# Reordering of the start-up: x normalisation, vector-row transpose, first weight splits and a Pool memset

A Trainium2 kernel in raw Bass, reviewed for correctness before it was run.

## The reference

~~~python
import jax, jax.numpy as jnp
from jax import lax
import numpy as np
D_MODEL = 1024
BATCH = 1
SEQ = 256
DEPTH = 2
DEC_BATCH = 8
DEC_SEQ = 4
PAST_LEN = 2048
PAGE_SIZE = 128
N_A_LAYERS = (DEPTH + 1) // 2
N_B_LAYERS = DEPTH // 2
N_VRES = max(N_B_LAYERS - 1, 0)
CHUNK = 128
A_WIDTH = 2 * D_MODEL
A_GROUPS = 8
A_GROUP_DIM = A_WIDTH // A_GROUPS
HEAD_DIM = 64
N_HEADS = D_MODEL // HEAD_DIM
LORA_W = 64
LORA_A = 64
LORA_V = 32
LORA_G = 160
D_FF = 2816
N_EXPERTS = 8
TOP_K = 2
RMS_EPS = 1e-6
LN_EPS = 1e-5
GN_EPS = 64e-5
kernel_name = "gmlp_chunk_rwkv7_hybrid_step"
def _rmsnorm(x, g):
    xf = x.astype(jnp.float32)
    y = xf * lax.rsqrt(jnp.mean(xf * xf, axis=-1, keepdims=True) + RMS_EPS)
    return (y * g.astype(jnp.float32)).astype(x.dtype)
def _layernorm(x, g, b):
    xf = x.astype(jnp.float32)
    xc = xf - jnp.mean(xf, axis=-1, keepdims=True)
    y = xc * lax.rsqrt(jnp.mean(xc * xc, axis=-1, keepdims=True) + LN_EPS)
    return (y * g.astype(jnp.float32) + b.astype(jnp.float32)).astype(x.dtype)
def _chunk_sgu_mix(h, w_in, b_in, ln_g, ln_b, w_s, b_s, w_out):
    bsz, t, _ = h.shape
    L = min(t, CHUNK)
    n_chunks = t // L
    z = jax.nn.gelu(h @ w_in + b_in, approximate=False)
    u, v = jnp.split(z, 2, axis=-1)
    v = _layernorm(v, ln_g, ln_b)
    mask = jnp.tril(jnp.ones((L, L), dtype=bool))
    w_c = jnp.where(mask, w_s[:, :L, :L], 0).astype(v.dtype)
    vc = v.reshape(bsz, n_chunks, L, A_GROUPS, A_GROUP_DIM)
    mixed = jnp.einsum("gts,bcsgd->bctgd", w_c, vc) + b_s[:, :L].T[:, :, None].astype(v.dtype)
    out = u * mixed.reshape(bsz, t, A_WIDTH)
    return out @ w_out, v
def _wkv7_scan(r, decay, k, v, kk, alpha, s0):
    def step(s, inp):
        r_t, w_t, k_t, v_t, kk_t, a_t = inp
        s_kk = jnp.einsum("bhij,bhj->bhi", s, kk_t)
        s = (s * w_t[:, :, None, :]
             - s_kk[..., None] * (kk_t * a_t)[:, :, None, :]
             + v_t[..., None] * k_t[:, :, None, :])
        y = jnp.einsum("bhij,bhj->bhi", s, r_t)
        return s, y
    xs = tuple(jnp.swapaxes(z, 0, 1) for z in (r, decay, k, v, kk, alpha))
    s_last, ys = lax.scan(step, s0, xs)
    return jnp.swapaxes(ys, 0, 1), s_last
def _rwkv7_mix(h, shift0, wkv0, v_first, vres, mu, w_rkv, w0, w1, w2, a0, a1, a2,
               g1, g2, k_k, k_a, r_k, lnx_g, lnx_b, w_out):
    bsz, t, _ = h.shape
    h_prev = jnp.concatenate([shift0[:, None, :].astype(h.dtype), h[:, :-1]], axis=1)
    xx = h_prev - h
    mixed = h[None] + xx[None] * mu[:, None, None, :]
    r, k, v = jnp.einsum("sbtd,sde->sbte", mixed[:3], w_rkv)
    xv, xw, xa, xg = mixed[2], mixed[3], mixed[4], mixed[5]
    w_log = -jax.nn.softplus(-(w0 + jnp.tanh(xw @ w1) @ w2)) - 0.5
    decay = jnp.exp(-jnp.exp(w_log.astype(jnp.float32)))
    if vres is None:
        v_first = v
    else:
        v0, v1, v2 = vres
        v = v + (v_first - v) * jax.nn.sigmoid(v0 + (xv @ v1) @ v2)
    alpha = jax.nn.sigmoid(a0 + (xa @ a1) @ a2)
    g = jax.nn.sigmoid(xg @ g1) @ g2
    def heads(z):
        return z.reshape(bsz, t, N_HEADS, HEAD_DIM).astype(jnp.float32)
    kk = heads(k * k_k)
    kk = kk / jnp.maximum(jnp.sqrt(jnp.sum(kk * kk, axis=-1, keepdims=True)), 1e-12)
    k = k * (1 + (alpha - 1) * k_a)
    rh, kh, vh, ah, wh = heads(r), heads(k), heads(v), heads(alpha), heads(decay)
    y, s_last = _wkv7_scan(rh, wh, kh, vh, kk, ah, wkv0.astype(jnp.float32))
    yc = y - jnp.mean(y, axis=-1, keepdims=True)
    y = yc * lax.rsqrt(jnp.mean(yc * yc, axis=-1, keepdims=True) + GN_EPS)
    y = y.reshape(bsz, t, D_MODEL) * lnx_g.astype(jnp.float32) + lnx_b.astype(jnp.float32)
    bonus = jnp.sum(rh * kh * r_k.astype(jnp.float32), axis=-1, keepdims=True) * vh
    y = (y + bonus.reshape(bsz, t, D_MODEL)).astype(h.dtype)
    out = (y * g) @ w_out
    return out, h[:, -1].astype(shift0.dtype), s_last.astype(wkv0.dtype), v_first
def _swiglu(h, wg, wu, wd):
    return (jax.nn.silu(h @ wg) * (h @ wu)) @ wd
def _moe(h, router, wg, wu, wd):
    shp = h.shape
    xt = h.reshape(-1, D_MODEL)
    logits = (xt @ router).astype(jnp.float32)
    top_v, top_i = lax.top_k(logits, TOP_K)
    top_w = jax.nn.softmax(top_v, axis=-1)
    gates = jnp.sum(jax.nn.one_hot(top_i, N_EXPERTS, dtype=jnp.float32) * top_w[..., None],
                    axis=1).astype(h.dtype)
    y = jnp.zeros_like(xt)
    for e in range(N_EXPERTS):
        y = y + gates[:, e:e + 1] * _swiglu(xt, wg[e], wu[e], wd[e])
    return y.reshape(shp)
def _trunk(x, shift_in, wkv_in, p):
    chunk_v, shift_out, wkv_out = [], [], []
    v_first = None
    for i in range(DEPTH):
        j = i // 2
        h = _rmsnorm(x, p["norm_mix_g"][i])
        if i % 2 == 0:
            y, v_rows = _chunk_sgu_mix(h, p["a_w_in"][j], p["a_b_in"][j], p["a_ln_g"][j],
                                       p["a_ln_b"][j], p["a_w_s"][j], p["a_b_s"][j],
                                       p["a_w_out"][j])
            chunk_v.append(v_rows)
        else:
            vres = None if j == 0 else (p["b_v0"][j - 1], p["b_v1"][j - 1], p["b_v2"][j - 1])
            y, s_row, s_wkv, v_first = _rwkv7_mix(
                h, shift_in[j], wkv_in[j], v_first, vres, p["b_mu"][j], p["b_w_rkv"][j],
                p["b_w0"][j], p["b_w1"][j], p["b_w2"][j], p["b_a0"][j], p["b_a1"][j],
                p["b_a2"][j], p["b_g1"][j], p["b_g2"][j], p["b_k_k"][j], p["b_k_a"][j],
                p["b_r_k"][j], p["b_lnx_g"][j], p["b_lnx_b"][j], p["b_w_out"][j])
            shift_out.append(s_row)
            wkv_out.append(s_wkv)
        x = x + y
        h = _rmsnorm(x, p["norm_ffn_g"][i])
        if i % 2 == 0:
            x = x + _swiglu(h, p["f_w_gate"][j], p["f_w_up"][j], p["f_w_down"][j])
        else:
            x = x + _moe(h, p["m_router"][j], p["m_w_gate"][j], p["m_w_up"][j], p["m_w_down"][j])
    return _rmsnorm(x, p["norm_out_g"]), chunk_v, shift_out, wkv_out
def setup_inputs(seed: int = 0) -> dict:
    key = jax.random.key(seed)
    ks = iter(jax.random.split(key, 64))
    D = D_MODEL
    def nrm(shape, scale):
        return jax.random.normal(next(ks), shape, jnp.float32) * scale
    def uni(shape, lo, hi):
        return jax.random.uniform(next(ks), shape, jnp.float32, lo, hi)
    return {
        "x_prompt": nrm((BATCH, SEQ, D), 1.0),
        "x_sample": nrm((DEC_BATCH, DEC_SEQ, D), 1.0),
        "state_shift": nrm((N_B_LAYERS, DEC_BATCH, D), 1.0),
        "state_wkv": nrm((N_B_LAYERS, DEC_BATCH, N_HEADS, HEAD_DIM, HEAD_DIM), 0.3),
        "norm_mix_g": 1.0 + nrm((DEPTH, D), 0.02),
        "norm_ffn_g": 1.0 + nrm((DEPTH, D), 0.02),
        "norm_out_g": 1.0 + nrm((D,), 0.02),
        "a_w_in": nrm((N_A_LAYERS, D, 2 * A_WIDTH), D ** -0.5),
        "a_b_in": nrm((N_A_LAYERS, 2 * A_WIDTH), 0.02),
        "a_ln_g": 1.0 + nrm((N_A_LAYERS, A_WIDTH), 0.02),
        "a_ln_b": nrm((N_A_LAYERS, A_WIDTH), 0.02),
        "a_w_s": nrm((N_A_LAYERS, A_GROUPS, CHUNK, CHUNK), 0.5 * CHUNK ** -0.5),
        "a_b_s": 1.0 + nrm((N_A_LAYERS, A_GROUPS, CHUNK), 0.1),
        "a_w_out": nrm((N_A_LAYERS, A_WIDTH, D), A_WIDTH ** -0.5),
        "b_mu": uni((N_B_LAYERS, 6, D), 0.0, 1.0),
        "b_w_rkv": nrm((N_B_LAYERS, 3, D, D), D ** -0.5),
        "b_w0": uni((N_B_LAYERS, D), -6.0, -1.0),
        "b_w1": nrm((N_B_LAYERS, D, LORA_W), D ** -0.5),
        "b_w2": nrm((N_B_LAYERS, LORA_W, D), 0.5 * LORA_W ** -0.5),
        "b_a0": nrm((N_B_LAYERS, D), 0.1),
        "b_a1": nrm((N_B_LAYERS, D, LORA_A), D ** -0.5),
        "b_a2": nrm((N_B_LAYERS, LORA_A, D), 0.5 * LORA_A ** -0.5),
        "b_v0": 1.0 + nrm((N_VRES, D), 0.1),
        "b_v1": nrm((N_VRES, D, LORA_V), D ** -0.5),
        "b_v2": nrm((N_VRES, LORA_V, D), 0.5 * LORA_V ** -0.5),
        "b_g1": nrm((N_B_LAYERS, D, LORA_G), D ** -0.5),
        "b_g2": nrm((N_B_LAYERS, LORA_G, D), LORA_G ** -0.5),
        "b_k_k": 0.85 + nrm((N_B_LAYERS, D), 0.02),
        "b_k_a": 1.0 + nrm((N_B_LAYERS, D), 0.02),
        "b_r_k": nrm((N_B_LAYERS, N_HEADS, HEAD_DIM), 0.1),
        "b_lnx_g": 1.0 + nrm((N_B_LAYERS, D), 0.02),
        "b_lnx_b": nrm((N_B_LAYERS, D), 0.02),
        "b_w_out": nrm((N_B_LAYERS, D, D), D ** -0.5),
        "f_w_gate": nrm((N_A_LAYERS, D, D_FF), D ** -0.5),
        "f_w_up": nrm((N_A_LAYERS, D, D_FF), D ** -0.5),
        "f_w_down": nrm((N_A_LAYERS, D_FF, D), D_FF ** -0.5),
        "m_router": nrm((N_B_LAYERS, D, N_EXPERTS), D ** -0.5),
        "m_w_gate": nrm((N_B_LAYERS, N_EXPERTS, D, D_FF), D ** -0.5),
        "m_w_up": nrm((N_B_LAYERS, N_EXPERTS, D, D_FF), D ** -0.5),
        "m_w_down": nrm((N_B_LAYERS, N_EXPERTS, D_FF, D), D_FF ** -0.5),
    }
def reference(x_prompt, x_sample, state_shift, state_wkv, norm_mix_g, norm_ffn_g, norm_out_g,
              a_w_in, a_b_in, a_ln_g, a_ln_b, a_w_s, a_b_s, a_w_out,
              b_mu, b_w_rkv, b_w0, b_w1, b_w2, b_a0, b_a1, b_a2, b_v0, b_v1, b_v2,
              b_g1, b_g2, b_k_k, b_k_a, b_r_k, b_lnx_g, b_lnx_b, b_w_out,
              f_w_gate, f_w_up, f_w_down, m_router, m_w_gate, m_w_up, m_w_down):
    p = dict(norm_mix_g=norm_mix_g, norm_ffn_g=norm_ffn_g, norm_out_g=norm_out_g,
             a_w_in=a_w_in, a_b_in=a_b_in, a_ln_g=a_ln_g, a_ln_b=a_ln_b, a_w_s=a_w_s,
             a_b_s=a_b_s, a_w_out=a_w_out, b_mu=b_mu, b_w_rkv=b_w_rkv, b_w0=b_w0, b_w1=b_w1,
             b_w2=b_w2, b_a0=b_a0, b_a1=b_a1, b_a2=b_a2, b_v0=b_v0, b_v1=b_v1, b_v2=b_v2,
             b_g1=b_g1, b_g2=b_g2, b_k_k=b_k_k, b_k_a=b_k_a, b_r_k=b_r_k, b_lnx_g=b_lnx_g,
             b_lnx_b=b_lnx_b, b_w_out=b_w_out, f_w_gate=f_w_gate, f_w_up=f_w_up,
             f_w_down=f_w_down, m_router=m_router, m_w_gate=m_w_gate, m_w_up=m_w_up,
             m_w_down=m_w_down)
    shift_zero = jnp.zeros((N_B_LAYERS, BATCH, D_MODEL), state_shift.dtype)
    wkv_zero = jnp.zeros((N_B_LAYERS, BATCH, N_HEADS, HEAD_DIM, HEAD_DIM), state_wkv.dtype)
    y_prompt, _, shift_p, wkv_p = _trunk(x_prompt, shift_zero, wkv_zero, p)
    y_sample, chunk_v_s, shift_s, wkv_s = _trunk(x_sample, state_shift, state_wkv, p)
    chunk_v_sample = jnp.stack(chunk_v_s)
    shift_prompt = jnp.stack(shift_p)
    wkv_prompt = jnp.stack(wkv_p)
    shift_sample = jnp.stack(shift_s)
    wkv_sample = jnp.stack(wkv_s)
    return (y_prompt, y_sample, chunk_v_sample, shift_prompt, wkv_prompt, shift_sample, wkv_sample)
_drawn_inputs = setup_inputs
def setup_inputs(seed=0):
    import zlib
    import numpy as np
    out = dict(_drawn_inputs(seed))
    spreads = {}
    factors = {'norm_out_g': 20.319,
     'a_ln_g': 7.74,
     'a_ln_b': 7.889,
     'b_lnx_g': 8.532,
     'b_lnx_b': 18.253,
     'b_k_k': 3.043}
    for name, (base, spread) in spreads.items():
        noise = np.random.default_rng([zlib.crc32(name.encode()), seed]).standard_normal(out[name].shape)
        drawn = base * np.exp(spread * noise) if base else spread * noise
        out[name] = __import__('jax').numpy.asarray(drawn.astype(out[name].dtype))
    for name, factor in factors.items():
        out[name] = (out[name] * factor).astype(out[name].dtype)
    return out
~~~

## The kernel before

This version passed the check below.

Parts that the change does not touch are left out, as marked.

~~~python
from contextlib import ExitStack
import concourse.bass as bass
from concourse import mybir
ALU = mybir.AluOpType
ACT = mybir.ActivationFunctionType
AX_X = mybir.AxisListType.X
F32 = mybir.dt.float32
F32R = mybir.dt.float32r
I32 = mybir.dt.int32
U32 = mybir.dt.uint32
P = 128
D, DC = 1024, 8
NP_, NB, NS = 256, 8, 4
SMP = NB * NS
T = NP_ + SMP
TILES = ((0, 128), (128, 128), (256, 32))
AW, AC = 2048, 16
G = 8
FF, FC = 2816, 22
H, HD = 16, 64
LW, LG = 64, 160
E_, CAP = 8, 96
CH = 64
RMS_EPS, LN_EPS, GN_EPS = 1e-6, 1e-5, 64e-5
DECAY = 0.6065306597126334
LEVELS = (1, 2, 4, 8, 16, 32)
SLOT = 2048
RING = 4
MRING = 8
ARENA = 49328
FRING = 3
HRING = 3
EPIECES = 33
ALL = E_ * EPIECES
def trunk_kernel(nc, a, out):
    with ExitStack() as ctx:
        def sb(name, shape, dt=F32):
            return ctx.enter_context(nc.sbuf_tensor(name, shape, dt))
        def sem(name):
            return ctx.enter_context(nc.semaphore(name))
        banks = [ctx.enter_context(nc.psum_tensor(f"bank{i}", [P, 512], F32)) for i in range(8)]
        xT = sb("xT", [P, DC, T])
        vec = sb("vec", [P, 256])
        vecrows = sb("vecrows", [P, 2, P])
        ident = sb("ident", [P, P])
        ones = sb("ones", [P, P])
        halves = sb("halves", [P, P])
        roots = sb("roots", [P, 2 * T])
# ... lines 49 to 52 left out
        with nc.sbuf_tensor("arena", [P, ARENA], F32) as arena:
            pass
        with ExitStack() as ff:
            def sbf(name, shape, dt=F32R):
                return ff.enter_context(nc.sbuf_tensor(name, shape, dt))
# ... lines 58 to 64 left out
        with ExitStack() as first:
            def sba(name, shape, dt=F32R):
                return first.enter_context(nc.sbuf_tensor(name, shape, dt))
            lowW = [sba(f"lowW{i}", [P, SLOT]) for i in range(RING)]
            inH, inL = sba("inH", [P, DC, T]), sba("inL", [P, DC, T])
            inW01 = [sba(f"inW{i}", [P, 1024]) for i in range(2)]
            onesR = sba("onesR", [P, P])
            sba("skip_a", [P, 128], F32)
            vH, vL = sba("vH", [P, AC, T]), sba("vL", [P, AC, T])
# ... lines 74 to 76 left out
        with ExitStack() as second:
            def sbb(name, shape, dt=F32R):
                return second.enter_context(nc.sbuf_tensor(name, shape, dt))
# ... lines 80 to 85 left out
        with ExitStack() as third:
            third.enter_context(nc.sbuf_tensor("skip_f", [P, 19712], F32))
            vP = third.enter_context(nc.sbuf_tensor("vP", [P, AC, T], F32))
        with ExitStack() as fourth:
            def sbd(name, shape, dt=F32R):
                return fourth.enter_context(nc.sbuf_tensor(name, shape, dt))
# ... lines 92 to 99 left out
        with ExitStack() as fifth:
            def sbe(name, shape, dt=F32R):
                return fifth.enter_context(nc.sbuf_tensor(name, shape, dt))
# ... lines 103 to 112 left out
        with nc.sbuf_tensor("ytk", [P, 3, 2, D], F32) as ytk:
# ... lines 114 to 126 left out
        Dh = nc.dram_tensor("token_rows", (T, D), F32, kind="Internal").ap()
        Dy = nc.dram_tensor("expert_rows", (E_ * CAP + 1, D), F32, kind="Internal").ap()
# ... lines 129 to 135 left out
        B = [RING * SLOT + DC * T * k for k in range(10)]
        TOK = B[9] + DC * T
        CHN = TOK + 9 * D
        VEC_ROWS = [("norm_mix_g", 16), ("norm_ffn_g", 16), ("norm_out_g", 8), ("a_b_in", 32),
# ... lines 140 to 145 left out
        VEC_N = at
        def vcol(name, c):
            return vec[:, col[name] + c:col[name] + c + 1]
        hT = tokens(B[0])
        uT = tokens(B[3], AC)
# ... lines 151 to 169 left out
        QR = view(B[4], 2 * DC * T, "p (c r t) -> p c r t", c=DC, r=2)
# ... lines 171 to 184 left out
        MS = view(0, RING * SLOT, "p (s i h t) -> p s i h t", s=4, i=2, h=H)
        KL, BL, KA, BA = range(4)
        XT = view(B[0], 2 * D, "p (i h t) -> p i h t", i=2, h=H)
        X = view(B[0] + 2048, D, "p (h t) -> p h t", h=H)
# ... lines 189 to 218 left out
        SB = slice(SMP, 2 * SMP)
# ... lines 220 to 248 left out
        LAST = E_ - 1
        psel = eview(rbase + 368, 48, "p (i k e) -> p i k e", i=3, k=2)
        tsel = eview(rbase + 416, 48, "p (i k e) -> p i k e", i=3, k=2)
        S = {}
        for name in """const pool_order vec_in x_in wsS_in vec_ready tr_ready xt_ready sq_ready
            norm_sum rms_ready rinv_ready h_ready f_hi f_lo f_xh f_xl bias_lo sq_sum gr_ready ws_tr ws_copied ws_masked z_ready gelu_done
            v_tr v_evac v_aggr std_ready v_rstd v_norm mix_ready mix_done ao_ready ffg_ready ffu_ready
            sg_ready hf_ready fd_ready masks end_tr end_rows shift_out xx_ready mx_ready
# ... lines 257 to 266 left out
        W_LO, X_HI, X_LO = 40, AC, DC + AC
# ... lines 268 to 281 left out
        for q in range(11):
            for w, name in ((w_g, "ffg_ready"), (w_u, "ffu_ready")):
                piece([(lambda s: fring[:, s, :].rearrange("p (k n) -> p k n", k=DC), w[:, :, 256 * q:256 * q + 256])],
                      "f_lo", W_LO + 2 * q + (name == "ffu_ready") + 1)
        w_d = a["f_w_down"][0].rearrange("(k p) n -> p k n", p=P)
        for c in range(DC):
            for hf in range(2):
                piece([(lambda s: fring[:, s, 0:11 * P].rearrange("p (k n) -> p k n", k=11),
                        w_d[:, 11 * hf:11 * hf + 11, P * c:P * c + P])], "f_lo", W_LO + 22 + 2 * c + hf + 1)
        piece([(lambda s: slot(s, "p (k n) -> p k n", n=DC * P, k=DC)[:, :, 0:LW], a["b_w1"][0].rearrange("(k p) n -> p k n", p=P)),
               (lambda s: slot(s, "p (k n) -> p k n", n=DC * P, k=DC)[:, :, LW:P], a["b_a1"][0].rearrange("(k p) n -> p k n", p=P))],
# ... lines 293 to 313 left out
        F_GU, FPIECES = 24, 38
        KV, KV_HI, KV_XH, KV_XL = 65, 78, 46, 54
        KV_AT = (0, 1, 2, 0, 1, 2, 0, 1, 3, 0, 2, 3)
        KV_FREE = (0, 0, 0, 2, 4, 6, 8, 10, 0, 14, 12, 18)
        ROW_XH, ROW_XL = KV_XH + 3 * DC, KV_XL + 3 * DC
# ... lines 319 to 322 left out
        def norm_pe(k, sq):
            nc.tensor.wait_ge(S["sq_sum"], (DC - 2) * k)
            nc.tensor.matmul(banks[6][:, 0:T], ones[:, :], sq[:, 0, :], start=True, stop=False)
            nc.tensor.wait_ge(S["sq_ready"], DC * k)
            nc.tensor.matmul(banks[6][:, 0:T], ones[:, :], sq[:, DC - 1, :], start=False, stop=True) \
                .then_inc(S["norm_sum"], 1)
        def norm_add(k, sq):
# ... lines 330 to 349 left out
        def norm_dve(k, gain, dst):
            nc.vector.wait_ge(S["rinv_ready"], k)
            for c in range(DC):
                nc.vector.scalar_tensor_tensor(
                    out=dst[:, c, :], in0=xT[:, c, :], scalar=vec[:, gain + c:gain + c + 1],
                    in1=rinv[:, :], op0=ALU.mult, op1=ALU.mult).then_inc(S["h_ready"], 1)
        steps = [("score", 0, 0), ("score", 0, 1), ("xt0", 0, 0), ("score", 0, 2), ("score", 0, 3), ("xt0", 0, 1),
# ... lines 357 to 367 left out
        QS_WITH = {("t1", 1, 2): 0, ("t1", 1, 3): 2, ("t1", 1, 5): 4, ("w1", 0): 6}
# ... lines 369 to 388 left out
        Q_PE = ("q_score", "q_x0", "q_t1", "q_x2", "q_s0", "q_qs", "q_w1", "q_u", "q_y", "q_st")
        Q_ACT = {"q_x0": "q_x0c", "q_t1": "q_t1c", "q_s0": "q_s0c", "q_w1": "q_w1c", "q_u": "q_uc", "q_st": "q_so"}
        Q_DVE = {"q_xt0": "q_xt0d", "q_x2": "q_x2c", "q_y": "q_yc"}
# ... lines 392 to 443 left out
        SILU_AT = (2, 6, 10, 14, 18, 21)
        MULT_AT = (4, 8, 12, 16, 20, 22)
        HID_AT = (6, 10, 14, 18, 21, 23)
        TRANSPOSE_AT = (5, 9, 13, 17, 20, 22)
        R_AT = (0, 1, 2, 3, 6, 7, 0, 1)
        BON = (2, 3, 0, 1, 2, 3, 6, 7)
        GATE_AT = (0, 4, 8, 12, 16, 20)
        UP_AT = (2, 6, 10, 14, 18, 21)
        ADD_AT = (14, 17, 20, 23, 26, 29)
        ROWS_AT = (5, 6, 7, 0, 1, 3)
        FIRST_AT = (2, 6, 7, 5)
# ... lines 455 to 460 left out
        def vec_rows(eng, lo, hi):
            at = 0
            for name, n in VEC_ROWS:
# ... lines 464 to 469 left out
                if lo <= at < hi:
                    eng.dma_start(vecrows[at % P:at % P + n, at // P, :], flat).then_inc(S["vec2_in" if lo else "vec_in"], 16)
                at += n
        block = ctx.enter_context(nc.Block())
# ... lines 474 to 573 left out
        def _(pool):
            g = nc.gpsimd
            count = [0]
            def step(ins):
                count[0] += 1
                ins.then_inc(S["pool_order"], 1)
                pool.wait_ge(S["pool_order"], count[0])
            step(g.memset(ident[:, :], 0.0))
            g.affine_select(out=ident[:, :], in_=ident[:, :], compare_op=ALU.not_equal, fill=1.0, base=0,
                            pattern=[[-1, P]], channel_multiplier=1).then_inc(S["const"], 1)
            g.memset(ones[:, :], 1.0).then_inc(S["const"], 1)
            g.memset(eps[:, 0:1], RMS_EPS).then_inc(S["const"], 1)
            g.memset(eps[:, 1:2], LN_EPS).then_inc(S["const"], 1)
            g.memset(eps[:, 2:3], GN_EPS).then_inc(S["const"], 1)
            step(g.memset(halves[:, :], 0.0))
            g.memset(halves[0:64, 0:64], 1.0).then_inc(S["const"], 1)
            g.memset(halves[64:128, 64:128], 1.0).then_inc(S["const"], 1)
            pool.wait_ge(S["const"], 7)
            step(g.memset(wsS, 0.0))
            pool.wait_ge(S["x_in"], 1)
            pool.wait_ge(S["x_sq"], 2)
            g.memset(vtok[:, 2, :], 0.0).then_inc(S["ws_masked"], 1)
            pool.wait_ge(S["ws_copied"], 2)
            g.affine_select(out=wsT, in_=wsT, compare_op=ALU.is_ge, fill=0.0, base=0,
                            pattern=[[0, G], [1, P]], channel_multiplier=-1).then_inc(S["ws_masked"], 1)
            pool.wait_ge(S["ws_masked"], 2)
            for b in range(NB):
                pool.dma_start(wsS[NS * b:NS * b + NS, :, NS * b:NS * b + NS],
                               wsT[0:NS, :, 0:NS]).then_inc(S["wsS_in"], 16)
            step(g.memset(lvlW, 0.0))
            for l, m in enumerate(LEVELS):
                xs = lvlW[:, l, 0, :].rearrange("p (n k s) -> p n k s", k=2, s=m)[:, :, 0, :]
                xt = lvlW[:, l, 1, :].rearrange("p (n k s) -> p n k s", k=2, s=m)[:, :, 1, :]
                n = P // (2 * m)
                step(g.memset(xs, 1.0))
                step(g.memset(xt, 1.0))
                step(g.affine_select(out=xs, in_=xs, compare_op=ALU.is_ge, fill=0.0, base=-m,
                                     pattern=[[-2 * m, n], [0, m]], channel_multiplier=1))
                step(g.affine_select(out=xs, in_=xs, compare_op=ALU.is_ge, fill=0.0, base=2 * m - 1,
                                     pattern=[[2 * m, n], [0, m]], channel_multiplier=-1))
                step(g.affine_select(out=xt, in_=xt, compare_op=ALU.is_ge, fill=0.0, base=0,
                                     pattern=[[-2 * m, n], [0, m]], channel_multiplier=1))
                step(g.affine_select(out=xt, in_=xt, compare_op=ALU.is_ge, fill=0.0, base=m - 1,
# ... lines 617 to 632 left out
            step(g.tensor_tensor(lvl, lvlW[:, :, :, 0:64], lvlW[:, :, :, 64:128], ALU.add))
            step(g.tensor_tensor(id64, ident[:, 0:64], ident[:, 64:128], ALU.add))
            bm = bmask[0:SMP]
            step(g.memset(bm, 1.0))
# ... lines 637 to 647 left out
            pool.wait_ge(landed[WA % RING], arrival[WA])
            mu_wa = vec[:, col["b_mu"] + 24:col["b_mu"] + 40].rearrange("p (i k) -> p k i", i=2)
            pool.wait_ge(S["ffu_ready"], FC)
            g.tensor_tensor(wa_mu.rearrange("p k (i n) -> p k i n", i=2), wa.rearrange("p k (i n) -> p k i n", i=2),
# ... lines 652 to 704 left out
            pool.wait_ge(S["rows_in"], 64)
            pool.wait_ge(S["vec_ready"], 2)
            gain3 = vec[:, col["norm_ffn_g"] + 8:col["norm_ffn_g"] + 16]
            g.tensor_tensor(router, router, bc(gain3, 2, [P, DC, E_]), ALU.mult).then_inc(S["r_const"], 1)
            step(g.memset(yS[0:1, :], 0.0))
# ... lines 710 to 758 left out
            e_round(0)
            pool.wait_ge(S["r_most"], 2)
            with pool.If(pool.value_load(most_i[0:1, 0:1], min_val=0, max_val=T) > CAP):
                for rd in (1, 2):
                    pool.wait_ge(S["c_add"], 6 * rd + 6)
                    e_round(rd)
        @block.scalar
        def _(act):
            vec_rows(act, 0, P)
            act.wait_ge(S["const"], 7)
            nc.scalar.activation(rt[:, 0:1], eps[:, 0:1], ACT.Sqrt)
            for i, (_, n) in enumerate(TILES):
                if i == 1:
                    act.wait_ge(landed[RING + 1], 16)
                    nc.scalar.activation(xsq[:, 1, :], xtok[:, 1, :], ACT.Square, accum_out=xstat[:, 0, 1:2]).then_inc(S["x_in"], 1)
                    act.wait_ge(S["x_in"], 1)
                else:
                    act.wait_ge(S["x_sq"], i // 2 + 1)
                nc.scalar.activation(xstat[0:n, 1, i:i + 1], xstat[0:n, 0, i:i + 1], ACT.Sqrt, bias=eps[0:n, 0:1],
                                     scale=1.0 / D).then_inc(S["std_ready"], 1)
            nc.scalar.activation(rt[:, 1:2], eps[:, 0:1], ACT.Gelu)
            act.wait_ge(S["vec_ready"], 1)
            def a_raw(n):
                return slot((n // 2) % RING, "p (k n) -> p k n", k=DC)[:, :, P * (n % 2):P * (n % 2) + P]
            def a_w_high(n):
                if n % 2 == 0:
                    act.wait_ge(landed[(n // 2) % RING], arrival[n // 2])
                if n >= 3:
                    act.wait_ge(S["z_ready"], n - 2)
                nc.scalar.activation(inW[n % 3], a_raw(n), ACT.Copy).then_inc(S["f_hi"], 1)
            def o_w_high(c):
                act.wait_ge(landed[c % RING], arrival[16 + c])
                if c == 0:
                    act.wait_ge(S["tr_ready"], 2 * DC + 2)
                elif c < 3:
                    act.wait_ge(S["z_ready"], 32)
                else:
                    act.wait_ge(S["ao_ready"], c - 2)
                nc.scalar.activation(outW[c % 3], slot(c % RING, "p (k n) -> p k n", k=AC), ACT.Copy) \
                    .then_inc(S["f_hi"], 1)
            nc.scalar.activation(onesR[:, :], ones[:, :], ACT.Copy)
            a_w_high(0)
            a_w_high(1)
            for c in range(DC):
                act.wait_ge(S["tr_ready"], c + 2)
                nc.scalar.activation(inH[:, c, :], banks[c][:, 0:T], ACT.Copy, scale=vcol("norm_mix_g", c)) \
                    .then_inc(S["h_ready"], 1)
            a_w_high(2)
            for g_ in range(32):
                act.wait_ge(S["z_ready"], g_ + 1)
                c = (g_ + 16) % 32
                dst = uT[:, c, :] if c < 16 else vT[:, c - 16, :]
                if g_ == 28:
                    act.wait_ge(S["v_norm"], 3)
                    nc.scalar.activation(bsH[:, :, :], bsB, ACT.Copy).then_inc(S["std_ready"], 1)
                nc.scalar.activation(dst, banks[g_ % 4][:, 0:T], ACT.Gelu,
                                     bias=vcol("a_b_in", c)).then_inc(S["gelu_done"], 1)
                if g_ + 3 < 32:
                    a_w_high(g_ + 3)
                if g_ == 29:
                    o_w_high(0)
                if g_ == 20:
                    act.wait_ge(S["v_aggr"], 3)
                    for i, (_, n) in enumerate(TILES):
                        nc.scalar.activation(lnrs[0:n, i, 0:1], lnmv[0:n, i, 1:2], ACT.Sqrt,
                                             bias=eps[0:n, 1:2]).then_inc(S["std_ready"], 1)
            def f_w_high(n):
                act.wait_ge(landed[(F_GU + n) % RING], arrival[F_GU + n])
                if n < FRING:
                    act.wait_ge(S["mix_done"], AC)
# ... lines 829 to 1179 left out
                    act.wait_ge(S["r_chain"], r_first + i + 1)
                    act.wait_ge(S["o_next"], 9 + i)
                    s_.activation(ytk[0:n, i, 0, 0:512], ytk[0:n, i, 0, 0:512], ACT.Copy, scale=ost[0:n, 2, i:i + 1]) \
                        .then_inc(S["h_act"], 1)
        @block.vector
        def _(dve):
            v = nc.vector
            def x_square(i):
                n = TILES[i][1]
                v.scalar_tensor_tensor(out=xsq[0:n, i, :], in0=xtok[0:n, i, :], scalar=1.0, in1=xtok[0:n, i, :],
                                       op0=ALU.mult, op1=ALU.mult, accum_out=xstat[0:n, 0, i:i + 1]) \
                    .then_inc(S["x_sq"], 1)
            def x_scale(i):
                n = TILES[i][1]
                dve.wait_ge(S["std_ready"], i + 1)
                v.reciprocal(xstat[0:n, 2, i:i + 1], xstat[0:n, 1, i:i + 1]).then_inc(S["x_scaled"], 1)
                dve.wait_ge(S["x_scaled"], 2 * i + 1)
                v.tensor_scalar(xnrow[0:n, i, :], xtok[0:n, i, :], xstat[0:n, 2, i:i + 1], None, ALU.mult) \
                    .then_inc(S["x_scaled"], 1)
            dve.wait_ge(landed[RING], 16)
            x_square(0)
            dve.wait_ge(landed[RING + 2], 16)
            x_square(2)
            x_scale(0)
            dve.wait_ge(S["tr_ready"], 1)
            v.tensor_copy(vec[:, 0:P], banks[7][:, 0:P]).then_inc(S["vec_ready"], 1)
            dve.wait_ge(landed[RING + 1], 16)
            x_scale(1)
            x_scale(2)
            def a_w_low(n):
                dve.wait_ge(S["f_hi"], n + 1)
                raw = slot((n // 2) % RING, "p (k n) -> p k n", k=DC)[:, :, P * (n % 2):P * (n % 2) + P]
                low = lowW[(n // 2) % RING].rearrange("p (k n) -> p k n", k=DC)[:, :, P * (n % 2):P * (n % 2) + P]
                v.tensor_tensor(low, raw, inW[n % 3].bitcast(F32), ALU.subtract).then_inc(S["f_lo"], 1)
            def o_w_low(c):
                dve.wait_ge(S["f_hi"], 32 + c + 1)
                raw = slot(c % RING, "p (k n) -> p k n", k=AC)
                low = lowW[c % RING].rearrange("p (k n) -> p k n", k=AC)
                v.tensor_tensor(low, raw, outW[c % 3].bitcast(F32), ALU.subtract).then_inc(S["f_lo"], 1)
            def v_evacuate(q):
                tb = (4, 5, 7)
                dve.wait_ge(S["v_tr"], q + 1)
                if q == 0:
                    dve.wait_ge(S["ws_masked"], 1)
                for i, (_, n) in enumerate(TILES):
                    v.tensor_copy(vtok[0:n, i, 512 * q:512 * q + 512], banks[tb[i]][0:n, :])
                    v.bn_stats(lnst[0:n, i, q, :], banks[tb[i]][0:n, :]).then_inc(S["v_evac"], 1)
            def v_scale(i):
                n = TILES[i][1]
                dve.wait_ge(S["rows_in"], 64)
                v.scalar_tensor_tensor(out=vtok[0:n, i, :], in0=vtok[0:n, i, :], scalar=lnmv[0:n, i, 0:1],
# ... lines 1231 to 1234 left out
            def x_columns(c):
                dve.wait_ge(S["tr_ready"], DC + 3 + c)
                v.tensor_copy(xT[:, c, :], banks[4 + c % 2][:, 0:T]).then_inc(S["xt_ready"], 1)
            dve.wait_ge(S["vec_ready"], 1)
            a_w_low(0)
            for c in range(DC):
# ... lines 1241 to 1243 left out
            for n in range(1, 32):
                a_w_low(n)
                if n == 21:
                    for hf in range(2):
                        dve.wait_ge(S["ws_tr"], hf + 1)
                        v.tensor_copy(wsT[:, 4 * hf:4 * hf + 4, :], banks[4 + hf][:, :].rearrange("p (g t) -> p g t", g=4)) \
                            .then_inc(S["ws_copied"], 1)
                    dve.wait_ge(S["tr_ready"], DC + 2)
                    v.tensor_copy(vec[:, P:VEC_N], banks[7][:, 0:VEC_N - P]).then_inc(S["vec_ready"], 1)
                if n == 22:
                    dve.wait_ge(S["vec_ready"], 2)
                    v.tensor_scalar(omka[:, :], vec[:, col["b_k_a"]:col["b_k_a"] + DC], -1.0, 1.0, ALU.mult, ALU.add)
                if n in (8, 12, 16, 20):
                    v_evacuate(n // 4 - 2)
# ... lines 1258 to 1290 left out
            def f_w_low(n):
                dve.wait_ge(S["f_hi"], W_LO + n + 1)
                w = f_words(n)
                v.tensor_tensor(fw[n % FRING][1][:, 0:w], fring[:, (F_GU + n) % RING, 0:w],
                                fw[n % FRING][0][:, 0:w].bitcast(F32), ALU.subtract).then_inc(S["f_lo"], 1)
            def f_x_low(c):
                dve.wait_ge(S["f_xh"], X_HI + c + 1)
# ... lines 1298 to 1354 left out
            v.tensor_tensor(xs[:, :, :, 1:NS], hs[:, :, :, 0:NS - 1], hs[:, :, :, 1:NS], ALU.subtract) \
                .then_inc(S["xx_ready"], 1)
            shift = vec[:, col["state_shift"]:col["state_shift"] + 64].rearrange("p (b c) -> p c b", c=DC)
            v.tensor_tensor(xs[:, :, :, 0], shift, hs[:, :, :, 0], ALU.subtract).then_inc(S["xx_ready"], 1)
            dve.wait_ge(S["xx_ready"], 6)
# ... lines 1360 to 1363 left out
            def kv_w_low(j):
                dve.wait_ge(S["f_hi"], KV_HI + j + 1)
                v.tensor_tensor(lowW[(KV + j) % RING][:, :], slot((KV + j) % RING, None), kvW[KV_AT[j]][:, :].bitcast(F32),
                                ALU.subtract).then_inc(S["f_lo"], 1)
            def kv_x_low(m):
                raw, high, low = ((m1T, xkH, xkL), (m0T, xvH, xvL), (m1T, xcH, xkL))[m]
# ... lines 1370 to 1782 left out
                                           in1=outg[0:n, :], op0=ALU.mult, op1=ALU.mult).then_inc(S["h_dve"], 1)
            with dve.Else():
                add_last(0)
                last_gain(1)
                last_gain(2)
                for i, (_, n) in enumerate(TILES):
                    dve.wait_ge(S["o_std"], i + 1)
                    v.tensor_scalar(ost[0:n, 0, i:i + 1], ost[0:n, 0, i:i + 1], 1.0 / D, RMS_EPS, ALU.mult, ALU.add) \
                        .then_inc(S["o_next"], 1)
                    add_half(1, i)
                for i, (_, n) in enumerate(TILES):
                    dve.wait_ge(S["o_std"], 3 + 2 * i + 2)
                    link(v.reciprocal(ost[0:n, 2, i:i + 1], ost[0:n, 1, i:i + 1]))
                    lo = 512 if i else 0
                    dve.wait_ge(S["c_add"], 9 + i + 1)
                    v.scalar_tensor_tensor(out=ytk[0:n, i, 0, lo:D], in0=xtk[0:n, i, lo:D], scalar=ost[0:n, 2, i:i + 1],
                                           in1=outg[0:n, lo:D], op0=ALU.mult, op1=ALU.mult).then_inc(S["h_dve"], 1)
        @block.tensor
        def _(pe):
            t = nc.tensor
            pe.wait_ge(S["const"], 7)
            pe.wait_ge(S["vec_in"], 16 * 6)
            t.transpose(banks[7][:, 0:P], vecrows[:, 0, :], ident[:, :]).then_inc(S["tr_ready"], 1)
            for i, (t0, n) in enumerate(TILES):
                pe.wait_ge(S["x_scaled"], 2 * i + 2)
                for c in range(DC):
                    if i == 0 and c == 7:
                        pe.wait_ge(S["vec_ready"], 1)
                    mm = t.transpose(banks[c][:, t0:t0 + n], xnrow[0:n, i, P * c:P * c + P], ident[0:n, 0:n])
                    if i == 2:
                        mm.then_inc(S["tr_ready"], 1)
            n_piece = [0]
            def arrived():
                n = n_piece[0]
                n_piece[0] += 1
                pe.wait_ge(landed[n % RING], arrival[n])
                return n % RING
            def v_transposes(q):
                pe.wait_ge(S["gelu_done"], 4 * q + 4)
                if q:
                    pe.wait_ge(S["v_evac"], 3 * q)
                for i, (t0, n) in enumerate(TILES):
                    for j in range(4):
                        mm = t.transpose(banks[(4, 5, 7)[i]][0:n, P * j:P * j + P], vT[:, 4 * q + j, t0:t0 + n],
                                         ident[:, :])
                mm.then_inc(S["v_tr"], 1)
            def f_product(bank, w2, x2, k, start, stop):
                for m, (l, r) in enumerate(((0, 0), (1, 0), (0, 1))):
                    mm = t.matmul(bank[:, 0:T], w2[l], x2[r][:, k, :], start=(start and m == 0), stop=(stop and m == 2))
                return mm
            for n in range(16):
                w = lowW[n % RING].rearrange("p (k n) -> p k n", k=DC)
                n_piece[0] += 1
                for j in range(2):
                    g_ = 2 * n + j
                    pe.wait_ge(S["f_lo"], g_ + 1)
                    if g_ >= 4:
                        pe.wait_ge(S["gelu_done"], g_ - 3)
# ... lines 1841 to 1846 left out
                if n == 9:
                    pe.wait_ge(S["v_evac"], 12)
                    pe.wait_ge(S["vec2_in"], 16 * 8)
                    for g_ in range(G):
                        mm = t.transpose(banks[4 + g_ // 4][:, P * (g_ % 4):P * (g_ % 4) + P], wsraw[:, g_, :], ident[:, :])
                        if g_ % 4 == 3:
                            mm.then_inc(S["ws_tr"], 1)
                    pe.wait_ge(S["vec2_in"], 16 * 8)
                    t.transpose(banks[7][:, 0:VEC_N - P], vecrows[0:VEC_N - P, 1, :], ident[0:VEC_N - P, 0:VEC_N - P]) \
                        .then_inc(S["tr_ready"], 1)
                if n in (2, 4, 6, 8):
                    v_transposes(n // 2 - 1)
                if 11 <= n < 15:
                    if n == 11:
                        pe.wait_ge(S["ws_copied"], 2)
                        pe.wait_ge(S["vec_ready"], 2)
                    for c in (2 * n - 22, 2 * n - 21):
                        if c >= 2:
                            pe.wait_ge(S["xt_ready"], c - 1)
                        for i, (t0, rows) in enumerate(TILES):
                            mm = t.transpose(banks[4 + c % 2][:, t0:t0 + rows], xtok[0:rows, i, P * c:P * c + P],
                                             ident[0:rows, 0:rows])
                        mm.then_inc(S["tr_ready"], 1)
            pe.wait_ge(S["v_norm"], 3)
            pe.wait_ge(S["bias_lo"], 1)
            pe.wait_ge(S["ws_masked"], 2)
            pe.wait_ge(S["wsS_in"], 16 * NB)
            for c in range(AC):
                if c < 4:
                    pe.wait_ge(S["gelu_done"], 29 + c)
                else:
                    pe.wait_ge(S["mix_done"], c - 3)
                t.matmul(banks[c % 4][:, 0:T], onesR[:, :], bsH[:, c // 2, :], start=True, stop=False, skip_group_check=True)
                t.matmul(banks[c % 4][:, 0:T], onesR[:, :], bsL[:, c // 2, :], start=False, stop=False, skip_group_check=True)
                for i, (t0, n) in enumerate(TILES):
                    w = wsT[:, c // 2, :] if i < 2 else wsS[:, c // 2, :]
# ... lines 1883 to 1886 left out
            for c in range(DC):
                w = lowW[c % RING].rearrange("p (k n) -> p k n", k=AC)
                n_piece[0] += 1
                pe.wait_ge(S["f_lo"], 32 + c + 1)
                if c >= 4:
                    pe.wait_ge(S["xt_ready"], DC + c - 3)
# ... lines 1893 to 1898 left out
            for n in range(22):
                q, up = n // 2, n % 2
                n_piece[0] += 1
                pe.wait_ge(S["f_lo"], W_LO + n + 1)
                w2 = [x[:, :].rearrange("p (k n) -> p k n", k=DC) for x in fw[n % FRING]]
                for j in range(2):
# ... lines 1905 to 1916 left out
            for n in range(22, FPIECES):
# ... lines 1918 to 1923 left out
                elif c >= 2 and hf == 0:
                    pe.wait_ge(S["hf_ready"], FC)
                pe.wait_ge(S["f_lo"], W_LO + n + 1)
                w2 = [x[:, 0:11 * P].rearrange("p (k n) -> p k n", k=11) for x in fw[n % FRING]]
                for k in range(11):
# ... lines 1929 to 1942 left out
            for hf in range(2):
                for j in range(4):
                    mm = t.transpose(banks[4 + hf][0:1 + NB, P * j:P * j + P], lastc[:, 4 * hf + j, :], ident[:, :])
                mm.then_inc(S["end_tr"], 1)
            def project(bank, w, x, ks, inc, first_wait=None):
# ... lines 1948 to 1983 left out
            def to_tokens(m):
# ... lines 1985 to 1990 left out
                for n in range(6 * m, 6 * m + 6):
# ... lines 1992 to 1995 left out
                    for j in range(4):
                        mm = t.transpose(banks[4 + n % 2][0:rows, P * j:P * j + P], src[:, 4 * q + j, t0:t0 + rows],
                                         ident[:, :])
                    mm.then_inc(S["tk_tr"], 1)
            decay_rate(0)
            decay_rate(1)
            for n in range(0, 24, 2):
                piece_no = n // 2
                assert n_piece[0] == KV + piece_no
                n_piece[0] += 1
                pe.wait_ge(S["f_lo"], KV_HI + piece_no + 1)
                w2 = [x[:, :].rearrange("p (k n) -> p k n", k=DC) for x in (kvW[KV_AT[piece_no]], lowW[(KV + piece_no) % RING])]
                for j in range(2):
# ... lines 2009 to 2043 left out
            BOTH = (slice(0, 64), slice(64, 128))
            CROSSED = (BOTH, BOTH[::-1])
# ... lines 2046 to 2066 left out
            for st in steps:
# ... lines 2068 to 2243 left out
                elif k == "q_s0":
# ... lines 2245 to 2252 left out
                    for q in range(NB // 2):
                        mm = t.transpose(banks[6][:, P * q:P * q + P], nat[p][:, q].rearrange("p h j -> p (h j)"), ident[:, :])
                    mm.then_inc(S["q_pe"], 1)
                elif k == "q_w1":
# ... lines 2257 to 2266 left out
                    for q in range(4):
                        mm = t.matmul(banks[7][SB, P * q:P * q + P], Qs[:, q, 0, :], ident[:, :],
                                      start=False, stop=True, skip_group_check=True)
                    mm.then_inc(S["q_pe"], 1)
# ... lines 2271 to 2287 left out
                elif k == "q_st":
# ... lines 2289 to 2297 left out
                    for q in range(NB // 2):
                        mm = t.matmul(bank[:, P * q:P * q + P], S0[p][:, 2 * q:2 * q + 2, :].rearrange("p b i -> p (b i)"),
                                      ident[:, :], start=(q == 0), stop=False, skip_group_check=True)
                    mm.then_inc(S["q_pe"], 1)
                    q_wait(pe, "q_kb", p)
# ... lines 2303 to 2329 left out
                elif k == "state":
                    pe.wait_ge(S["s_done"], 4)
                    q_wait(pe, "q_so", 6)
                    for q in range(DC // 2):
                        mm = t.matmul(banks[6][:, P * q:P * q + P], St[:, 0, 2 * q:2 * q + 2, :].rearrange("p c i -> p (c i)"),
                                      ident[:, :], start=(q == 0), stop=True, skip_group_check=True)
                    mm.then_inc(S["end_tr"], 1)
                elif k == "gate":
# ... lines 2338 to 2368 left out
            def row_transposes(n):
# ... lines 2370 to 2372 left out
                for j in range(4):
                    mm = t.transpose(banks[ROWS_AT[n]][0:rows, P * j:P * j + P], xT[:, 4 * q + j, t0:t0 + rows], ident[:, :])
                mm.then_inc(S["h_tr"], 1)
            pe.wait_ge(S["r_const"], 10)
# ... lines 2377 to 2395 left out
            for i, (_, n) in enumerate(TILES):
                for j in range(i + 1):
                    nj = TILES[j][1]
                    lhs = tri[0:n, 0:n] if j == i else ones[0:nj, 0:n]
                    mm = t.matmul(banks[4][0:n, 32 + 8 * i:40 + 8 * i], lhs, chosen[0:nj, j, 0:8],
                                  start=first, stop=(j == i), skip_group_check=True)
# ... lines 2402 to 2405 left out
            for c in (0, DC - 1):
                for i, (t0, n) in enumerate(TILES):
                    mm = t.matmul(banks[2][0:n, i:i + 1], sq3[:, c, t0:t0 + n], ones[:, 0:1],
                                  start=(c == 0 and i == 0), stop=(c > 0), skip_group_check=True)
            mm.then_inc(S["norm_sum"], 1)
# ... lines 2411 to 2429 left out
            def e_tokens(rd, e):
# ... lines 2431 to 2434 left out
                for c in range(DC):
                    if main(rd) and e == 0 and c % 4 == 0:
                        pe.wait_ge(S["x0_high"], c // 4 + 1)
                    mm = t.transpose(banks[2 + c // 4][:, CAP * (c % 4):CAP * (c % 4) + CAP],
                                     hS[:, c // 4, P * (c % 4):P * (c % 4) + P] if main(rd) and e == 0 else
                                     xrow[:, e % 2, P * c:P * c + P], ident[0:CAP, 0:CAP])
                    if c % 4 == 3:
                        mm.then_inc(S["e_xtr"], 1)
# ... lines 2443 to 2447 left out
            def e_hidden(rd, e, q):
# ... lines 2449 to 2451 left out
                for j in range(4 if q < 5 else 2):
                    mm = t.transpose(banks[6 + q % 2][:, CAP * j:CAP * j + CAP], hS[:, q % 2, P * j:P * j + P],
                                     ident[0:CAP, 0:CAP])
                mm.then_inc(S["e_htr"], 1)
            def down(g, k, hf):
# ... lines 2457 to 2479 left out
            def e_round(rd):
# ... lines 2481 to 2489 left out
                for g in range(ALL):
# ... lines 2491 to 2526 left out
                    if main(rd) and g == 2:
                        for j in range(3):
                            nj = TILES[j][1]
                            mm = t.matmul(banks[5][:, 64:72], ones[0:nj, :], chosen[0:nj, j, 0:8], start=(j == 0), stop=(j == 2))
                        mm.then_inc(S["r_pos"], 1)
                    if main(rd) and g == 12:
# ... lines 2533 to 2548 left out
OUTS = {"y_prompt": (1, NP_, D), "y_sample": (NB, NS, D), "chunk_v": (1, NB, NS, AW), "shift_prompt": (1, 1, D),
        "wkv_prompt": (1, 1, H, HD, HD), "shift_sample": (1, NB, D), "wkv_sample": (1, NB, H, HD, HD)}
def kernel(**inputs):
# ... lines 2552 to 2556 left out
    for name, value in inputs.items():
# ... lines 2558 to 2561 left out
        a[name] = nc.dram_tensor(name, value.shape, mybir.dt.from_np(value.dtype), kind="ExternalInput").ap()
    out = {name: nc.dram_tensor("out_" + name, shape, F32, kind="ExternalOutput").ap() for name, shape in OUTS.items()}
# ... lines 2564 to 2567 left out
~~~

## The change

The change shortens the path from the arrival of x to the first projection. Tile 0 is scaled and transposed without waiting for the parameter rows, whose transpose moves to columns 384:512 of bank 7, clear of the x columns, and runs just before tile 2. The Scalar engine splits the first two weight blocks before it needs `vec` and makes `onesR` later. The Pool memset of `vtok[:, 2, :]` is held back until the first weight low parts are done.

~~~diff
--- before.py
+++ after.py
@@ -591,8 +591,9 @@
             pool.wait_ge(S["const"], 7)
             step(g.memset(wsS, 0.0))
             pool.wait_ge(S["x_in"], 1)
             pool.wait_ge(S["x_sq"], 2)
+            pool.wait_ge(S["f_lo"], 4)
             g.memset(vtok[:, 2, :], 0.0).then_inc(S["ws_masked"], 1)
             pool.wait_ge(S["ws_copied"], 2)
             g.affine_select(out=wsT, in_=wsT, compare_op=ALU.is_ge, fill=0.0, base=0,
                             pattern=[[0, G], [1, P]], channel_multiplier=-1).then_inc(S["ws_masked"], 1)
@@ -776,9 +777,8 @@
                     act.wait_ge(S["x_sq"], i // 2 + 1)
                 nc.scalar.activation(xstat[0:n, 1, i:i + 1], xstat[0:n, 0, i:i + 1], ACT.Sqrt, bias=eps[0:n, 0:1],
                                      scale=1.0 / D).then_inc(S["std_ready"], 1)
             nc.scalar.activation(rt[:, 1:2], eps[:, 0:1], ACT.Gelu)
-            act.wait_ge(S["vec_ready"], 1)
             def a_raw(n):
                 return slot((n // 2) % RING, "p (k n) -> p k n", k=DC)[:, :, P * (n % 2):P * (n % 2) + P]
             def a_w_high(n):
                 if n % 2 == 0:
@@ -795,16 +795,17 @@
                 else:
                     act.wait_ge(S["ao_ready"], c - 2)
                 nc.scalar.activation(outW[c % 3], slot(c % RING, "p (k n) -> p k n", k=AC), ACT.Copy) \
                     .then_inc(S["f_hi"], 1)
-            nc.scalar.activation(onesR[:, :], ones[:, :], ACT.Copy)
             a_w_high(0)
             a_w_high(1)
+            act.wait_ge(S["vec_ready"], 1)
             for c in range(DC):
                 act.wait_ge(S["tr_ready"], c + 2)
                 nc.scalar.activation(inH[:, c, :], banks[c][:, 0:T], ACT.Copy, scale=vcol("norm_mix_g", c)) \
                     .then_inc(S["h_ready"], 1)
             a_w_high(2)
+            nc.scalar.activation(onesR[:, :], ones[:, :], ACT.Copy)
             for g_ in range(32):
                 act.wait_ge(S["z_ready"], g_ + 1)
                 c = (g_ + 16) % 32
                 dst = uT[:, c, :] if c < 16 else vT[:, c - 16, :]
@@ -1197,16 +1198,16 @@
                 v.tensor_scalar(xnrow[0:n, i, :], xtok[0:n, i, :], xstat[0:n, 2, i:i + 1], None, ALU.mult) \
                     .then_inc(S["x_scaled"], 1)
             dve.wait_ge(landed[RING], 16)
             x_square(0)
+            x_scale(0)
             dve.wait_ge(landed[RING + 2], 16)
             x_square(2)
-            x_scale(0)
-            dve.wait_ge(S["tr_ready"], 1)
-            v.tensor_copy(vec[:, 0:P], banks[7][:, 0:P]).then_inc(S["vec_ready"], 1)
             dve.wait_ge(landed[RING + 1], 16)
             x_scale(1)
             x_scale(2)
+            dve.wait_ge(S["tr_ready"], 1)
+            v.tensor_copy(vec[:, 0:P], banks[7][:, 3 * P:4 * P]).then_inc(S["vec_ready"], 1)
             def a_w_low(n):
                 dve.wait_ge(S["f_hi"], n + 1)
                 raw = slot((n // 2) % RING, "p (k n) -> p k n", k=DC)[:, :, P * (n % 2):P * (n % 2) + P]
                 low = lowW[(n // 2) % RING].rearrange("p (k n) -> p k n", k=DC)[:, :, P * (n % 2):P * (n % 2) + P]
@@ -1800,15 +1801,14 @@
         @block.tensor
         def _(pe):
             t = nc.tensor
             pe.wait_ge(S["const"], 7)
-            pe.wait_ge(S["vec_in"], 16 * 6)
-            t.transpose(banks[7][:, 0:P], vecrows[:, 0, :], ident[:, :]).then_inc(S["tr_ready"], 1)
             for i, (t0, n) in enumerate(TILES):
+                if i == 2:
+                    pe.wait_ge(S["vec_in"], 16 * 6)
+                    t.transpose(banks[7][:, 3 * P:4 * P], vecrows[:, 0, :], ident[:, :]).then_inc(S["tr_ready"], 1)
                 pe.wait_ge(S["x_scaled"], 2 * i + 2)
                 for c in range(DC):
-                    if i == 0 and c == 7:
-                        pe.wait_ge(S["vec_ready"], 1)
                     mm = t.transpose(banks[c][:, t0:t0 + n], xnrow[0:n, i, P * c:P * c + P], ident[0:n, 0:n])
                     if i == 2:
                         mm.then_inc(S["tr_ready"], 1)
             n_piece = [0]
~~~

## The check

The check is the build for the chip, then a run in the instruction-level simulator with its race detector on. The run must end, and the outputs must be finite and agree with the reference within bounds. The ways it can end:

A. it passes
B. a data race: two accesses to the same memory (SBUF, PSUM or DRAM) that nothing orders, a PSUM bank conflict among them
C. a semaphore race: a wait that different increments can meet, or an increment or clear that is not ordered with a wait and can change what the wait sees
D. deadlock or hang: instructions wait on each other for ever, whether the build finds the cycle, the simulator stops, or the run times out
E. NaN or inf turns up in an output or on the way
F. wrong values: finite, but they differ from the reference by more than the check allows
G. a read of memory that was never written or still holds another tile's data, or an access out of bounds
H. the build refuses the kernel: no space, an operand or instruction that the hardware rules do not allow, or a check of the builder such as low-precision accumulation
I. the chip stops the program with an error

## The review, before the run

**Vector order and counts.** The new order is `x_square(0)`, `x_scale(0)`, `x_square(2)`, `x_scale(1)`, `x_scale(2)`, then the `vec` copy.
- `x_scale(0)` needs `std_ready` 1, which Scalar gives after `x_sq` 1, so it needs nothing from tile 2.
- Scalar's pass for tile 2 needs `x_sq` 2, which precedes `x_scale(1)` on Vector.
- `x_scaled` still runs 1 to 6, and Tensor waits for 2, 4 and 6.
- No cycle: Vector's wait for `tr_ready` 1 comes after all of `x_scale`. Tensor's parameter transpose needs only `vec_in` 96 and its own earlier work.

**`tr_ready` values.** The parameter transpose still gives the first increment, because only tile 2's x transposes increment, after it. Scalar's `tr_ready >= c + 2` still means column block c is complete. All these increments come from one engine in order.

**Scalar moves.**
- `a_w_high(0)` and `a_w_high(1)` now run before `vec_ready` 1. They read landed ring slots and write `inW[0]` and `inW[1]`, not `vec`.
- If those buffers overlay the square scratch, Scalar has already waited for `x_sq` 2 and done its own Square.
- They cannot safely overlay `xnrow` in the old version either, since `vec_ready` 1 then came before `x_scale(1)`.
- `vcol("norm_mix_g", c)` is still read after the wait.
- `onesR` is written before the first Gelu that increments `gelu_done`. Its visible matmuls follow `gelu_done` 29, a later increment of the same engine.

**Pool wait.** `f_lo` 4 comes from `a_w_low(3)`. That needs `f_hi` 4, then `z_ready` 1, then the first product. Vector does not need `ws_masked` 1 until `v_evacuate(0)` at n = 8, so there is no deadlock. Delaying the memset only adds order.

**Bank 7, bytes.** The x transposes write columns 0:288 (T = 288). The parameter transpose writes 384:512, all 128 partitions, inside the 512-column bank. The Vector copy reads exactly what was written, so there is no overwrite and no unwritten read. `v_transposes(0)` later rewrites columns up to 512, but it waits for `gelu_done` 4, which follows Scalar's `vec_ready` wait.

**Bank 7, engines.** This is the place that deserves the least trust. The old `if i == 0 and c == 7: pe.wait_ge(S["vec_ready"], 1)` kept Tensor out of bank 7 until Vector had copied the rows, and it is gone.

Tensor now transposes the rows and increments `tr_ready` to 1. It waits for `x_scaled` 6 and issues eight transposes, the last into `banks[7][:, 256:288]`. Vector, once `tr_ready` is 1, runs `v.tensor_copy(vec[:, 0:P], banks[7][:, 3 * P:4 * P])`.

`x_scaled` 6 is signalled by `x_scale(2)`, before the copy in Vector's order, so it does not show that the copy has finished. `vec_ready` 1 comes after the copy, but only Scalar and Vector wait for it here. Nothing orders Vector's read against Tensor's last write, and both span all four quadrants of bank 7.

The Trainium skill's page "PSUM — Partial Sum Buffer" says that a Tensor write and a Vector read of one bank and quadrant at the same time collide even at disjoint columns, so guarding must be by bank. Moving to columns 384:512 removes the byte overlap only.

The windows are close. `x_scale(2)` is short, so `x_scaled` is probably already 6 when the parameter transpose ends. Vector's copy takes about (120 + 128)/0.96 = 258 ns by the skill's cycle table. Tensor starts its eight 32-column transposes in the same window, and the eighth writes bank 7. Seven short transposes may outlast the copy, so a check of actual overlap in time might stay silent. A check of ordering would not.

Scalar's read of bank 7 is safe: it follows both `vec_ready` 1 and `tr_ready` 9.

**Numerics.** The arithmetic is unchanged.

Chances: A 0.32, B 0.60, C 0.01, D 0.02, E 0.01, F 0.01, G 0.01, H 0.01, I 0.01.

Forecast: B.

## The result

The version failed with a data race.

~~~text
PsumBankConflict: PSUM bank conflict (core 0): DVE READ(bank7) and the earlier PE WRITE(bank7) both use PSUM bank 7, partitions 0-31, and nothing orders them: the earlier instruction is PE instruction #25 and engine DVE is only synchronized with PE instructions through #17. Two engines may not access one 2048-byte PSUM bank within the same 32-partition quadrant at the same time, reads included and whether or not their bytes overlap (here partitions 0-127 on PE and 0-127 on DVE): the bank is one single-ported RAM per partition and the hardware does not arbitrate. On trn2 the NEFF runs to completion and NRT reports TRAINIUM_NC_ERROR_TYPE_PSUM_COLLISION (NRT_EXEC_COMPLETED_WITH_ERR, code 1004), a colliding read can return corrupted data and a colliding Activation or DVE write is mostly dropped; measured for every pairing of a PE write, an Activation read or write and a DVE read or write in one block, clean across quadrants and across banks. Order the two with a semaphore wait, or put them on different banks. (neuron-cc's scheduler fences such pairs, in a pass concourse does not run; Tile serializes the accesses to each PSUM bank.)
Prior Instruction I-10369 :  PE Matmult out=[dt.float32@bank7_set+256:[[512, 128], [1, 32]]] in=[dt.float32@ident_set:[[128, 32], [1, 32]], dt.float32@arena_set+34176:[[49328, 32], [1, 128]]] start_tensor_calc=True stop_tensor_calc=True is_transpose=True tile_size=(32, 128) tile_position=(0, 0)  update:S[tr_ready]++1
Current Instruction I-6607 : DVE TensorCopy wait:S[tr_ready]>=1 out=[dt.float32@vec_set:[[256, 128], [1, 128]]] in=[dt.float32@bank7_set+384:[[512, 128], [1, 128]]]  update:S[vec_ready]++1
~~~

## The repair

A later version passed the same check. Against the failing version:

~~~diff
--- before.py
+++ after.py
@@ -1802,18 +1802,20 @@
         def _(pe):
             t = nc.tensor
             pe.wait_ge(S["const"], 7)
             for i, (t0, n) in enumerate(TILES):
                 if i == 2:
                     pe.wait_ge(S["vec_in"], 16 * 6)
                     t.transpose(banks[7][:, 3 * P:4 * P], vecrows[:, 0, :], ident[:, :]).then_inc(S["tr_ready"], 1)
                 pe.wait_ge(S["x_scaled"], 2 * i + 2)
                 for c in range(DC):
+                    if i == 2 and c == 7:
+                        pe.wait_ge(S["vec_ready"], 1)
                     mm = t.transpose(banks[c][:, t0:t0 + n], xnrow[0:n, i, P * c:P * c + P], ident[0:n, 0:n])
                     if i == 2:
                         mm.then_inc(S["tr_ready"], 1)
             n_piece = [0]
             def arrived():
                 n = n_piece[0]
                 n_piece[0] += 1
                 pe.wait_ge(landed[n % RING], arrival[n])
                 return n % RING
~~~

## Why

The fault is on bank 7, between Tensor's last x transpose and Vector's copy of the parameter columns.

In the failing version Tensor issues eight transposes for tile 0, eight for tile 1, then `t.transpose(banks[7][:, 3 * P:4 * P], vecrows[:, 0, :], ident[:, :]).then_inc(S["tr_ready"], 1)`, then eight for tile 2. Counting transposes, the parameter transpose is the 17th. The 25th is tile 2 with c = 7, which writes `banks[c][:, t0:t0 + n]`, that is bank 7, columns 256:288.

These are the numbers in the message. DVE "is only synchronized with PE instructions through #17", and the prior instruction, PE #25, writes `bank7_set+256` with 32 columns.

Vector waits `dve.wait_ge(S["tr_ready"], 1)` and then reads `banks[7][:, 3 * P:4 * P]`, printed as `bank7_set+384`. The first `tr_ready` increment comes from the parameter transpose. That wait therefore covers Tensor's work up to the 17th transpose, including the earlier bank 7 writes of tiles 0 and 1. It covers nothing after it.

The other direction is open too. Between the parameter transpose and its tile 2 transposes Tensor waits only for `x_scaled` 6. Vector signals that in `x_scale(2)`, ahead of the copy in its own order, so the wait does not show that the copy is done. `vec_ready` 1 follows the copy, but Tensor does not wait for it before transpose 25.

The parent version had that wait: `if i == 0 and c == 7:` with `pe.wait_ge(S["vec_ready"], 1)`, before Tensor's first x write to bank 7. The change removed it and moved the parameter columns to 384:512. The move is needed for the bytes, because the parameter transpose now follows tile 0's write of columns 0:128. It does not separate the two engines, because the conflict is per bank and 32-partition quadrant. Both accesses span partitions 0-127; the message names 0-31 first.

The repair adds `if i == 2 and c == 7:` and `pe.wait_ge(S["vec_ready"], 1)`. The first `vec_ready` increment comes from the copy itself, and the second in the printed code is a later Vector copy that needs `tr_ready` `DC + 2`, so value 1 can only mean the first copy has completed. Transpose 25 now starts after Vector has left the bank. This is a cure by real ordering.

It adds no cycle. In Tensor's order the parameter transpose, which Vector's copy waits for, stands before the new wait. Otherwise Vector reaches its copy after the x tiles have landed and its `x_square` and `x_scale` work is issued. The `x_scale` work needs Scalar's `std_ready`, which Scalar gives before its own `vec_ready` wait.

The repair touches nothing else. The Pool wait on `f_lo`, the Scalar reordering and the move of `onesR` stay as they were, and the later version passes with them.

The evidence does not settle how much the two accesses overlap in time. The message reports a missing order and lists the Tensor write as the earlier of the two. Whether the failing version's output values would have been right is not run.

## On a chip

Yes, it can do harm: the skill page on PSUM says hardware does not arbitrate a Tensor write against a Vector read in one bank and quadrant, even at disjoint columns, and that the run ends with status 1004 and colliding reads mostly get wrong data. Here that read fills the first 128 columns of `vec`. Whether the two meet in time on a chip was not run; the claim rests on the skill page and the tool message.

## The review in hindsight

The review was right. The deciding step was that `x_scaled` 6 is signalled "before the copy in Vector's order, so it does not show that the copy has finished", joined with the remark that moving to columns 384:512 "removes the byte overlap only". It named both accesses that the tool printed.

One weakness is the 0.32 left on A. The doubt the review states on this point is that seven short transposes may outlast a 258 ns copy, so that a check of actual overlap in time might stay silent. The check rejects the pair because "nothing orders them", so the missing semaphore edge should have weighed more than an estimate of durations.

## What to carry to other kernels

When a wait is removed because two engines now use different columns of a PSUM bank, check whether it also kept them apart on the bank; the conflict is per bank and 32-partition quadrant, whatever the columns. For each read of a bank, find both orderings: the wait after the writer's last earlier write, and the wait that holds back the writer's next write until the read is done. A counter that the reading engine signals before its read does not show that the read is done.
